# A change to a kernel

A Trainium2 kernel in raw Bass. Each change is traced through the code before it is run; then its result is given, and at the end why.

## The inputs

From the reference program:

~~~python
D_MODEL = 1024
BATCH = 1
SEQ = 256
DEPTH = 1
HEAD_DIM = 64
MIX_WIDTH = D_MODEL
ATT_HEADS = 8
GDN_HEADS = 8
ATT_WIDTH = ATT_HEADS * HEAD_DIM
GDN_WIDTH = GDN_HEADS * HEAD_DIM
MOBA_BLOCK = 256
MOBA_TOPK = 3
MOBA_QCHUNK = 32
GDN_CHUNK = 64
CONV_WIDTH = 4
D_FF = 4 * D_MODEL
REL_BUCKETS = 32
REL_MAX_EXACT = 16
REL_MAX_DIST = 128
EPS = 1e-6
IN_SIZES = [ATT_WIDTH, ATT_WIDTH, ATT_WIDTH, 3 * GDN_WIDTH, GDN_WIDTH, GDN_HEADS, GDN_HEADS]
IN_COLS = sum(IN_SIZES)
CONV_WIDTH_2 = D_MODEL
CONV_K = 3
RET_HEADS = 4
RET_QK_DIM = D_MODEL // RET_HEADS
RET_V_DIM = 2 * RET_QK_DIM
RET_QK = RET_HEADS * RET_QK_DIM
RET_V = RET_HEADS * RET_V_DIM
CHUNK = 128
ROPE_BASE = 10000.0
D_FF_2 = -(-8 * D_MODEL // (3 * 256)) * 256
IN_SIZES_2 = (CONV_WIDTH_2, CONV_WIDTH_2, CONV_WIDTH_2, RET_QK, RET_QK, RET_V, RET_V, D_MODEL, D_MODEL)
N_IN = sum(IN_SIZES_2)
_drawn_inputs = setup_inputs
def setup_inputs(seed=0):
    out = dict(first_inputs(seed))
    for name, value in second_inputs(seed + 1).items():
        if name != "x":
            out[name + "_2"] = value
    return out
def setup_inputs(seed=0):
    import zlib
    import numpy as np
    out = dict(_drawn_inputs(seed))
    spreads = {}
    factors = {'g_ret_2': 6.306, 'g_ffn_2': 3.732}
    for name, (base, spread) in spreads.items():
        noise = np.random.default_rng([zlib.crc32(name.encode()), seed]).standard_normal(out[name].shape)
        drawn = base * np.exp(spread * noise) if base else spread * noise
        out[name] = __import__('jax').numpy.asarray(drawn.astype(out[name].dtype))
    for name, factor in factors.items():
        out[name] = (out[name] * factor).astype(out[name].dtype)
    return out
~~~

## The kernel

This version passes the check below. Parts that the changes do not touch are left out, as marked.

~~~python
import math
from contextlib import ExitStack
import numpy as np
import concourse.bass as bass
from concourse import mybir
F32 = mybir.dt.float32
FR = mybir.dt.float32r
ALU = mybir.AluOpType
ACT = mybir.ActivationFunctionType
AXX = mybir.AxisListType.X
EPS = 1e-6
S = 256
# ... lines 13 to 112 left out
        self.sem, self.at, self.strict = sem, {}, False
    def begin(self, e):
        self.e, self.n, self.met, self.arrivals = e, 0, {}, {}
    def tick(self, *names):
        self.n += 1
        for name in names:
            self.at[name] = self.n
        return 1
    def mark(self, name):
        self.at[name] = self.n
    def wait_ge(self, by, name):
        value = by.at[name] if self.strict else by.at.get(name, 1)
        if value and self.met.get(by, 0) < value:
            self.met[by] = value
            self.e.wait_ge(by.sem, value)
    def wait_dma(self, sem, value=16):
# ... lines 129 to 140 left out
def cols(c):
    return slice(c * 512, c * 512 + 512)
# ... lines 143 to 150 left out
def place(k):
    c = k % 4 // 2 * 128
    return k // 4 * 2 + k % 2, slice(c, c + 128)
# ... lines 154 to 158 left out
def memory(nc, top):
    M = Memory()
    def sb(stack, name, shape, dt=F32):
        return stack.enter_context(nc.sbuf_tensor("t_" + name, shape, dt))
    M.banks = top.enter_context(nc.psum_tensor("banks", [128, 8, 512], F32))
    M.bank = [M.banks[:, i, :] for i in range(8)]
    M.raw = sb(top, "raw", [128, RR, U])
    M.wh = sb(top, "wh", [128, HR, U], FR)
    M.wl = sb(top, "wl", [128, HR, U], FR)
    M.hx = sb(top, "hx", [128, 8, 2, S], FR)
    M.hh, M.hl = M.hx[:, :, 0, :], M.hx[:, :, 1, :]
    M.x = sb(top, "x", [128, 2, D])
    M.xt = sb(top, "xt", [128, 2, D])
    M.ident = sb(top, "ident", [128, 128])
    M.small = sb(top, "small", [128, 256])
    st = M.st = sb(top, "st", [128, 128])
    M.half = sb(top, "half", [128, 128])
    hold = sb(top, "hold", [128, 2048])
    M.wbc = hold[:, 0:1024]
    M.rest = M.wbc.rearrange("p (i n) -> p i n", i=2)
    M.junk, M.junk2 = hold[:, 1024:1536], hold[:, 1536:2048]
    M.ms, M.mp, M.part, M.xpart = st[:, 0:2], st[:, 2:4], st[:, 4:8], st[:, 8:12]
    M.lg, M.sp = st[:, 16:24], st[:, 24:32]
    M.mv, M.rs = st[:, 40:44].rearrange("p (n w) -> p n w", w=2), st[:, 44:46]
# ... lines 183 to 187 left out
        M.dU = sb(p1, "dU", [128, 16, 128])
        M.AT = hold[:].rearrange("p (s n) -> p s n", n=128)
        tab = M.tab = sb(p1, "tab", [128, 10, 128])
        gs = M.gs = sb(p1, "gs", [128, 256])
        M.rbc = sb(p1, "rbc", [128, S])[:]
        cin1 = cin[:].rearrange("p a b -> p (a b)")
        cout1 = cout[:].rearrange("p a s -> p (a s)")
        M.ng8 = kb[:, 0, 0:384]
        M.xT = cout1[:, 0:8 * S]
        M.X = cin1[:, 0:1024].rearrange("p (s n) -> p s n", s=16)
        M.sq = cin1[:, 0:2048]
        M.zz = cin1[:, 2048:3072].rearrange("p (t n) -> p t n", t=2)
        M.nearby = M.xt[:].rearrange("p t (s n) -> p (t s) n", n=128)
        M.XT = M.xt[:, 0, :].rearrange("p (s n) -> p s n", n=64)
        fold = tab[:, 7:10, :].rearrange("p a n -> p (a n)")
        M.levels = [fold[:, 64 * l:64 * l + 64] for l in range(len(LEVELS))]
        M.same64, M.eye64 = fold[:, 192:256], fold[:, 256:320]
        M.kT = cout1[:, 0:1024].rearrange("p (j s) -> p j s", j=4)
        M.kq = cout1[:, 1024:3072].rearrange("p (j c w n) -> p j c w n", j=4, c=2, w=2)
        M.kd = tm[:, 0, 0:512]
        M.triu, M.nstrict, M.ones, M.near, M.same, delta, M.cap = (tab[:, i, :] for i in range(7))
        M.delta = delta[:, 0:BASE]
        M.ab = M.dU[:, 0:2, :].rearrange("p a n -> p (a n)")
        M.sa, M.eb = (gs[:, i:i + 16].rearrange("p (c h) -> p c h", c=2) for i in (0, 16))
        M.sa1, M.eb1, M.sn = gs[:, 0:16], gs[:, 16:32], gs[:, 32:48]
        M.ea, M.beta, M.graw, M.gcum = gs[:, 48:56], gs[:, 56:72], gs[:, 72:88], gs[:, 88:104]
        M.fold = gs[:, 208:224]
        M.eg, M.kdx, M.rn, M.so = gs[:, 104:120], gs[:, 120:136], gs[:, 136:168], gs[:, 176:192]
        M.ab_ = M.ng8[:, 0:128].rearrange("p (s i) -> p s i", i=BASE)
        M.xc = M.ng8[:, 128:256].rearrange("p (s i) -> p s i", i=BASE)
        M.pr = M.ng8[:, 256:384].rearrange("p (s i) -> p s i", i=BASE)
        M.co = M.sq[:, 1024:2048]
        M.Ug = [heads(kb[:, g, :]) for g in range(2)]
        M.zt = cout1[:, 0:1024].rearrange("p (c n) -> p c n", c=2)
        M.vn, M.S1 = tm[:, 1, 0:512], tm[:, 1, 512:768]
        M.o_all = M.sq[:, 0:1024].rearrange("p (c n) -> p c n", c=2)
        M.qs, M.r1 = M.sq[:, 1024:1536], M.sq[:, 1536:2048]
        M.osq = kb[:].rearrange("p c n -> p (c n)")
        with ExitStack() as pa:
            M.qT = sb(pa, "qT", [128, 4, S])
            M.kTa = sb(pa, "kTa", [128, 4, S])
            M.va = sb(pa, "va", [128, 2, 512])
            M.P = sb(pa, "P", [128, 2, 384])
            M.PT = sb(pa, "PT", [128, 2, 384])
            M.T = sb(pa, "T", [128, 2, 384])
            M.oh, M.ng = M.PT[0:32, 0, :], M.PT[0:8, 1, :]
            M.rb, M.rrow = M.va[0:32, 0, 0:8], M.va[0:8, 1, 0:384]
            def four(own, other):
                return [own[:, 0, :], own[:, 1, :], other[:, 0:384], other[:, 384:768]]
            M.wab = M.P[:, 0, 0:256]
            M.Ps, M.PTs, M.Ts = four(M.P, cin1[:, 1024:1792]), four(M.PT, cout1[:, 0:768]), four(M.T, M.xt[:, 1, :])
    with ExitStack() as p2:
        M.up = sb(p2, "up", [128, 2, 512])
        M.tail = sb(p2, "tail", [128, 2, 512])
        M.rl = sb(p2, "rl", [128, 2, 512])
        M.sqb = sb(p2, "sqb", [128, 2, 512])
        M.mh = sb(p2, "mh", [128, 6, S], FR)
        M.ml = sb(p2, "ml", [128, 6, S], FR)
# ... lines 246 to 252 stand in the diff
            M.yh = sb(pc, "yh", [128, 8, S], FR)
            M.yl = sb(pc, "yl", [128, 8, S], FR)
            M.uc = sb(pc, "uc", [128, 2, 2, S + 2])
            M.gcv = sb(pc, "gcv", [128, 2, 2, S])
            M.cv = sb(pc, "cv", [128, 2, 2, S])
# ... lines 258 to 267 stand in the diff
        M.gl_ = sb(p3, "gl_", [128, 8, S], FR)
        M.bn = sb(p3, "bn", [128, 2, 8])
    with ExitStack() as p4:
        M.gl = sb(p4, "gl", [128, 2, 512])
        M.gsum = sb(p4, "gsum", [128, 2, 512])
        M.usum = sb(p4, "usum", [128, 2, 512])
        M.gtail = sb(p4, "gtail", [128, 2, 512])
        M.utail = sb(p4, "utail", [128, 2, 512])
        M.fh = sb(p4, "fh", [128, 4, S], FR)
        M.fl = sb(p4, "fl", [128, 4, S], FR)
    return M
def build(nc, A, out):
    with ExitStack() as top:
        M = memory(nc, top)
        PE, AC, DV, PO = (Line(top.enter_context(nc.semaphore(n + "_done"))) for n in ("pe", "act", "dve", "pool"))
        raw_in = [top.enter_context(nc.semaphore(f"raw_in{i}")) for i in range(RR)]
        LD = {n: top.enter_context(nc.semaphore("in_" + n)) for n in (
            "x0", "x1", "small", "ident", "tab", "onehot", "neg", "rbT", "scr", "skew", "post_mix", "post_mlp",
            "dist", "rope", "g_final", "pre", "wab", *(f"T{h}" for h in range(8)), *(f"xT{p}" for p in range(4)),
            *(f"W{i}_{p}" for i, n in PIECES.items() for p in range(n - 1)))}
        s_out = top.enter_context(nc.semaphore("out_written"))
        at = {}
        H, W = (M.hh, M.hl), (M.wh, M.wl)
        bank, st, gs, tab, ident = M.bank, M.st, M.gs, M.tab, M.ident
        acc = [[0, 1], [2, 3]]
        TAPS = [("tap", a, 3) for a in range(8)]
        def par(name):
            a, w = SM[name]
            return M.small[:, a:a + w]
        def tensor(e):
            q = PE
            q.begin(e)
            free, turn, unit = [None] * 8, [0], [0]
            def take(tile, b=None):
                if b is None:
                    b = 4 + turn[0] % 4
                    turn[0] += 1
                at[tile] = b
                return b
            def opened(b):
                if free[b]:
                    q.wait_ge(*free[b])
            def drain(b, by, name):
                free[b] = (by, name)
            def next_unit():
                i = unit[0]
                unit[0] += 1
                return i
            def all_of(by, name):
                return lambda k: q.wait_ge(by, name)
            def transpose(o, i):
                q.wait_dma(LD["ident"])
                return e.transpose(o, i, ident[:])
# ... lines 321 to 352 left out
            def wide_unit(tile, arrived, by, name, mid=None, pair=None):
# ... lines 354 to 363 left out
                for k in range(8):
                    arrived(k)
                    for w in range(2):
                        for c in range(2):
                            wk = slice(k * 256 + c * 128, k * 256 + c * 128 + 128)
# ... lines 369 to 406 left out
            def a_pair(name, act, arrived, ks, outs, hooks={}, ahead=0):
# ... lines 408 to 415 left out
                for t, n_ in order:
# ... lines 417 to 429 left out
                    elif kk == 1 and n == 2 and c == 1:
                        m.then_inc(q.sem, q.tick(*[("unit", i0)] * t))
            def c_block(name, arrived, drains, mid=None, banks=(None, None)):
                outs = [[take((name, t), banks[t])] for t in range(2)]
                a_unit("C", (name, "first"), H, arrived, range(0, 4), outs, True, False)
                if mid:
                    mid()
                a_unit("C", name, H, arrived, range(4, 8), outs, False, True)
                for t in range(2):
                    drain(outs[t][0], *drains[t])
# ... lines 440 to 443 left out
            def between(g, drains):
# ... lines 445 to 447 left out
                for t in range(2):
# ... lines 449 to 459 left out
                    for k in range(8):
                        q.wait_ge(DV, ("lo", i0 + k // 4))
                        for n, (a, w) in enumerate(((0, 0), (0, 1), (1, 0))):
# ... lines 463 to 468 left out
                            elif n == 2 and k == 7:
# ... lines 470 to 528 left out
            for u in range(6):
# ... lines 530 to 534 left out
                elif u == 3:
# ... lines 536 to 551 left out
            c_block("z", x_in, [(AC, ("zz", t)) for t in range(2)])
# ... lines 553 to 565 left out
            def att_scores(p):
# ... lines 567 to 571 left out
                for w, b in enumerate(bs):
                    r = slice(64 * w, 64 * w + 64)
                    e.matmul(bank[b][:, 0:128], M.qT[r, p, 0:128], M.kTa[r, p, 0:128], start=True, stop=True)
                for w, b in enumerate(bs):
                    r = slice(64 * w, 64 * w + 64)
                    e.matmul(bank[b][:, 128:384], M.qT[r, p, 128:256], M.kTa[r, p, :], start=True,
                             stop=True).then_inc(q.sem, q.tick(("S", 2 * p + w)))
# ... lines 579 to 627 left out
            c_block("va", x_in, [(AC, ("va", t)) for t in range(2)], banks=(2, 3))
            q.mark("w_in read")
            def blocks(b, i, left, right):
                for a in range(2):
                    p = slice(64 * a, 64 * a + 64)
# ... lines 633 to 681 left out
            def solve(c, rhs):
                b = solved[c] = take(("v", c))
                opened(b)
                for h in range(8):
                    for a in range(2):
                        p = slice(64 * a, 64 * a + 64)
# ... lines 688 to 796 left out
            for t in range(2):
                for c in range(2):
                    drain(2 * t + c, DV, ("m", "mix2", t, c))
            between("mix2", [(AC, ("vv", 0, t)) for t in range(2)])
            q.mark("mix2")
            x_mix2 = lambda k: q.wait_ge(DV, ("xl", "mix2", 1, k))
            for i in range(4):
                wide_unit(("xc", i), x_mix2, DV, ("gcv", i))
                wide_unit(("gc", i), x_mix2, DV, ("gcs0", i), pair=0)
                wide_unit(("gb", i), x_mix2, DV, ("gbs0", i), pair=2)
            def rotate(h, w):
                wide_unit(("rot", h, w), x_mix2, DV, ("turned0", h, w))
            def scores(h):
                b = take(("sc", h), h)
                opened(b)
                q.wait_ge(PO, ("rot", h, 0))
                q.wait_ge(PO, ("rot", h, 1))
                for m_ in range(2):
                    for dk in range(2):
                        m = e.matmul(bank[b][:, m_ * S:m_ * S + S], M.kr[:, 2 * h + dk, m_ * 128:m_ * 128 + 128],
                                     M.qr[:, 2 * h + dk, :], start=dk == 0, stop=dk == 1)
                m.then_inc(q.sem, q.tick(("sc", h)))
                drain(b, DV, ("DP", h))
            for h in range(4):
                rotate(h, 0)
                rotate(h, 1)
                if h >= 1:
                    scores(h - 1)
                if h == 0:
                    for k in range(4):
                        a_unit("A", ("wa", k), (M.yh, M.yl), lambda k: q.wait_ge(DV, ("cyl", k // 2)),
                               (2 * k, 2 * k + 1), acc, k == 0, k == 3)
                    for t in range(2):
                        for c in range(2):
                            drain(2 * t + c, AC, ("ya", t, c))
            wide_unit(("g", 0, 0), x_mix2, DV, ("gsm", 0, 0))
            wide_unit(("g", 0, 1), x_mix2, DV, ("gsm", 0, 1))
            scores(3)
            q.mark("conv done")
            def turn_merged(cb):
                for p in (2 * cb, 2 * cb + 1):
                    b = take(("mt", p))
                    opened(b)
                    for t in range(2):
                        for kk in range(2):
                            k = 2 * p + kk
                            q.wait_ge(DV, ("mg", t, cb))
                            m = transpose(bank[b][:, kk * S + t * 128:kk * S + t * 128 + 128],
                                          M.xt[:, t, k * 128:k * 128 + 128])
                    m.then_inc(q.sem, q.tick(("mt", p)))
                    drain(b, DV, ("mgl", p))
            def sigmoid_block(which, cb, mid=None):
# ... lines 849 to 866 stand in the diff
                    for cb in range(2):
                        sigmoid_block(0, cb)
                else:
                    for k in range(2):
                        a_unit("A", ("wr", h, k), (M.rh, M.rlo), lambda k: q.wait_ge(DV, ("rlo", h - 1, k // 2)),
                               (2 * k, 2 * k + 1), acc, h == 1 and k == 0, False)
                for u in range(2):
                    b = take(("rtt", h, u))
                    opened(b)
                    q.wait_ge(DV, ("rt", h, 1))
                    for a in range(2):
                        for n in range(2):
                            m = transpose(bank[b][:, a * S + n * 128:a * S + n * 128 + 128],
                                          M.rt[:, n, (2 * u + a) * 128:(2 * u + a) * 128 + 128])
                    m.then_inc(q.sem, q.tick(("rtt", h, u)))
                    drain(b, DV, ("ry", h, u))
                if h == 3:
                    sigmoid_block(1, 0)
            for k in range(2):
                a_unit("A", ("wr", 4, k), (M.rh, M.rlo), lambda k: q.wait_ge(DV, ("rlo", 3, k // 2)),
                       (2 * k, 2 * k + 1), acc, False, k == 1)
            for t in range(2):
                drain(2 * t, DV, ("mg0", t))
                drain(2 * t + 1, AC, ("yr1", t))
            sigmoid_block(1, 1, lambda: turn_merged(0))
            merged = lambda k, t=0: q.wait_ge(DV, ("mgl", k // 2))
            a_unit("A", ("wo", 0), (M.gh, M.gl_), merged, (0, 1), acc, True, False)
            turn_merged(1)
            a_unit("A", ("wo", 1), (M.gh, M.gl_), merged, (2, 3), acc, False, False)
            first = {}
            for tile in ("fg", "fu"):
                turn[0] += turn[0] % 2
                first[tile] = take((tile, 0))
                take((tile, 0, 1))
            def turn_tile(t):
                for p, b in enumerate((0, 1, 2, 3) if t else (0, 1, first["fu"], first["fu"] + 1)):
                    take(("turn", "ffn", t, p), b)
                    opened(b)
                    for k in tiles_of(p):
                        q.wait_ge((DV, AC)[p // 2], ("xn", "ffn", t, p // 2))
                        m = transpose(bank[b][:, place(k)[1]], M.xt[:, t, k * 128:k * 128 + 128])
                    m.then_inc(q.sem, q.tick(("turn", "ffn", t, p)))
                    drain(b, DV, ("xl", "ffn", t, tiles_of(p)[1]))
            def added_back(t):
                for c in range(2):
                    drain(2 * t + c, DV, ("add", "ffn", t, c))
            def turn_first():
                added_back(0)
                turn_tile(0)
            a_pair("wo", (M.gh, M.gl_), merged, (4, 5, 6, 7), acc, {(1, 18): turn_first})
            added_back(1)
            q.mark("ffn")
            pairs = [(tile, first[tile], next_unit()) for tile in ("fg", "fu")]
            for t in range(2):
                ts_ = slice(t * 128, t * 128 + 128)
                for tile, b, i in pairs:
# ... lines 923 to 929 left out
                    for k in range(8):
                        q.wait_ge(DV, ("xl", "ffn", t, k))
                        for w in range(t + 1):
                            for c in range(2):
                                wk = slice(k * 256 + c * 128, k * 256 + c * 128 + 128)
# ... lines 935 to 958 left out
        def scalar(e):
# ... lines 960 to 962 left out
            def hi(upto):
                while done[0] < min(upto + 1, len(PLAN)):
# ... lines 965 to 970 left out
                    e.copy(M.wh[:, h, :], M.raw[:, r, :]).then_inc(q.sem, q.tick(("hi", i)))
# ... lines 972 to 974 left out
            def hi_piece(p, parts):
# ... lines 976 to 983 left out
                e.copy(M.wh[:, i % HR, p * n:p * n + n], M.raw[:, i % RR, p * n:p * n + n]).then_inc(
# ... lines 985 to 1009 left out
            def between(g, w, taken, dst):
# ... lines 1011 to 1028 left out
                for t in range(2):
                    q.wait_ge(PE, ("first", g, t))
                    e.copy(dst[:, t, :], bank[at["first", g, t]][:]).then_inc(q.sem, q.tick(taken(t)))
# ... lines 1032 to 1049 left out
            e.copy(M.ab, bank[at["ab"]][:, 0:S]).then_inc(q.sem, q.tick("ab"))
# ... lines 1051 to 1057 left out
            e.copy(M.rbc, bank[at["roots"]][:, 0:S]).then_inc(q.sem, q.tick("rbc"))
# ... lines 1059 to 1064 left out
            def token_major(w):
                for c in range(2):
                    b = at["tm", w, c]
                    q.wait_ge(PE, ("tm", w, c))
                    e.copy(M.tm[:, c, w * 512:w * 512 + 512], bank[b][:]).then_inc(q.sem, q.tick(("tm", w, c)))
# ... lines 1070 to 1075 left out
            for u in range(6):
# ... lines 1077 to 1080 left out
                elif u == 0:
# ... lines 1082 to 1101 left out
                elif u == 5:
# ... lines 1103 to 1125 left out
            for c in range(2):
                for w, dst in enumerate((M.kT[:, :, c * 128:c * 128 + 128], M.kq[:, :, c, 0, :], M.kq[:, :, c, 1, :])):
                    q.wait_ge(PE, ("kT", c, w))
                    e.copy(dst, quarters(bank[at["kT", c, w]][:])).then_inc(q.sem, q.tick(("kT", c, w)))
# ... lines 1130 to 1138 left out
            def att_turn(p):
                for h in (2 * p, 2 * p + 1):
# ... lines 1141 to 1143 left out
                    e.copy(M.PTs[h % 4], bank[at["Pt", h]][:, 0:384]).then_inc(q.sem, q.tick(("PT", h)))
            def att_out(p):
                q.wait_ge(PE, ("PV", p))
                q.wait_ge(PE, "w_in read")
                e.copy(M.hh[:, p, :], bank[3][:, 0:256]).then_inc(q.sem, q.tick(("oh", p)))
            for i in range(2):
                q.wait_ge(PE, ("co", i))
                e.copy(M.co[:, i * 512:i * 512 + 512], bank[i][:]).then_inc(q.sem, q.tick(("co", i)))
# ... lines 1152 to 1161 left out
            for g in range(2):
                q.wait_ge(PE, ("Xt", g))
                e.copy(M.X[:, 8 * g:8 * g + 8, :], heads(bank[at["Xt", g]][:])).then_inc(q.sem, q.tick(("X", 0, g)))
                att_exp(2 + g)
            att_out(0)
            for l in range(len(LEVELS)):
                if l:
                    for g in range(2):
                        q.wait_ge(PE, ("Xi", l, g))
                        e.copy(M.XT[:, 8 * g:8 * g + 8, :], heads(bank[at["Xi", l, g]][:])).then_inc(
# ... lines 1172 to 1175 left out
                for g in range(2):
                    q.wait_ge(PE, ("R", l, g))
                    e.copy(dst[:, 8 * g:8 * g + 8, :], heads(bank[at["R", l, g]][:])).then_inc(
# ... lines 1179 to 1185 left out
            def first_half(c):
# ... lines 1187 to 1189 left out
                e.copy(M.vn[0:64, :], bank[at["v", c]][0:64, :]).then_inc(q.sem, q.tick(("y1", c)))
            def second_half(c):
                q.wait_ge(PE, ("vm", c))
                e.copy(M.vn[64:128, :], bank[at["v", c]][64:128, :]).then_inc(q.sem, q.tick(("v", c)))
# ... lines 1194 to 1200 left out
            e.copy(M.S1, bank[at["s1"]][:, 0:256]).then_inc(q.sem, q.tick("s1"))
# ... lines 1202 to 1205 left out
            def turn_y(c):
                q.wait_ge(PE, ("ty", c))
                e.copy(M.hh[:, 4:8, c * 128:c * 128 + 128], quarters(bank[at["ty", c]][:])).then_inc(
# ... lines 1209 to 1216 left out
            hi_halves()
            next_unit()
            turn_y(1)
            between("mlp", par("pre_mlp"), lambda t: ("up", t), M.up)
            def tail(i):
                q_ = i % 2
                q.wait_ge(PE, ("f", i))
                if i >= 4:
                    q.wait_ge(DV, ("fs", i - 2))
                e.copy(halves(M.tail[:, q_, :]), both(M.banks, at["f", i], 1)).then_inc(q.sem, q.tick(("tail", i)))
            def leading(i):
                q_, r = i % 2, i % 3
                q.wait_ge(DV, ("sqb", i))
                if i >= 3:
                    q.wait_ge(PE, (("down", i - 3), 1))
                e.copy(M.mh[:, 2 * r:2 * r + 2, :].rearrange("p a s -> p (a s)"), M.sqb[:, q_, :]).then_inc(
                    q.sem, q.tick(("mh", i)))
            for i in range(2, 16):
                next_unit()
                if i == 2:
                    leading(0)
                    leading(1)
                tail(i)
                leading(i)
                next_unit()
                if i == 9:
                    q.wait_ge(DV, "sp0")
                    e.activation(M.sp, M.sp, ACT.Exp).then_inc(q.sem, q.tick("sp1"))
                    q.wait_ge(q, "sp1")
                    e.activation(M.sp, M.sp, ACT.Ln, bias=1.0).then_inc(q.sem, q.tick("sp2"))
            next_unit()
            next_unit()
            between("mix2", par("g_mix"), lambda t: ("vv", 0, t), M.vv)
            q.mark("mix2")
            q.wait_ge(PE, "mix2")
            q.wait_ge(DV, "mix2")
            rests = [0]
            def rest(tile, seen):
                s = rests[0] % 2
                rests[0] += 1
                q.wait_ge(PE, tile)
                if seen:
                    q.wait_ge(DV, seen)
                e.copy(halves(M.rest[:, s, :]), both(M.banks, at[tile], 1)).then_inc(q.sem, q.tick((tile, "rest")))
            for i in range(4):
                next_unit()
                rest(("xc", i), ("gcs", i - 1) if i else None)
                next_unit()
                rest(("gc", i), ("gbs", i - 1) if i else None)
                next_unit()
                rest(("gb", i), ("gcv", i))
                q.wait_ge(DV, ("cvg", i))
# ... lines 1269 to 1274 stand in the diff
                next_unit()
                rest(("rot", h, 1), ("turned", h - 1, 1) if h else ("gbs", 3))
                if h == 0:
                    for k in range(4):
                        next_unit()
                    for t in range(2):
# ... lines 1281 to 1286 stand in the diff
            for by in (PE, DV, PO):
                q.wait_ge(by, "conv done")
            def sigmoid_block(which, cb, slot, mid=None):
                next_unit()
                if mid:
                    mid()
                next_unit()
                for t in range(2):
                    q.wait_ge(PE, (("sg", which, cb), t))
                    if which:
                        q.wait_ge(DV, ("yag", t, 1))
                    e.activation(M.sg[:, slot, t, :], bank[at[("sg", which, cb), t]][:], ACT.Sigmoid).then_inc(
                        q.sem, q.tick(("sg", which, cb, t)))
            for h in range(4):
                if h:
                    next_unit()
                    next_unit()
# ... lines 1304 to 1310 stand in the diff
                    rest(("g", h, u), ("gsm", h - 1, u) if h else ("turned", 3, u))
                    gated = M.gt[:, 2 * u:2 * u + 2, :]
                    q.wait_ge(DV, ("gsm", h, u))
                    e.activation(gated, gated, ACT.Silu).then_inc(q.sem, q.tick(("gts", h, u)))
                if h == 0:
                    for cb in range(2):
                        sigmoid_block(0, cb, cb)
# ... lines 1318 to 1323 stand in the diff
                        q.wait_ge(PE, (("wr", h, 1), 1))
                    e.copy(M.rh[:, 2 * u:2 * u + 2, :], M.ry[:, 2 * u:2 * u + 2, :]).then_inc(
                        q.sem, q.tick(("rh", h, u)))
                if h == 3:
                    sigmoid_block(1, 0, 0)
            next_unit()
            next_unit()
            for t in range(2):
                q.wait_ge(PE, (("wr", 4, 1), t))
                q.wait_ge(PE, ("rtt", 3, 1))
                e.copy(M.rt[:, t, :], bank[2 * t + 1][:]).then_inc(q.sem, q.tick(("yr1", t)))
            def turn_merged(cb):
                for p in (2 * cb, 2 * cb + 1):
                    q.wait_ge(PE, ("mt", p))
                    e.copy(M.gh[:, 2 * p:2 * p + 2, :], halves(bank[at["mt", p]][:])).then_inc(
                        q.sem, q.tick(("mgh", p)))
            sigmoid_block(1, 1, 1, lambda: turn_merged(0))
            next_unit()
            turn_merged(1)
            next_unit()
            next_unit()
            next_unit()
            w = par("g_ffn")
            norm_x("ffn", 0)
            scale_x("ffn", 0)
            for k in range(8):
                if k in (4, 6):
                    norm_half("ffn", 1, k // 2 - 2)
                leading_of_x("ffn", 0, k, w)
            scale_x("ffn", 1)
            for k in range(8):
                leading_of_x("ffn", 1, k, w)
            q.mark("ffn")
            for by in (PE, DV, PO):
                q.wait_ge(by, "ffn")
            for i in range(11):
                q_ = i % 2
                next_unit()
                q.wait_ge(PE, ("fg", i))
                if i >= 2:
                    q.wait_ge(DV, ("fl", i - 2))
                e.copy(halves(M.gtail[:, q_, :]), both(M.banks, at["fg", i], 1)).then_inc(q.sem, q.tick(("gtail", i)))
                q.wait_ge(DV, ("gsum", i))
                e.activation(M.gl[:, q_, :], M.gsum[:, q_, :], ACT.Silu).then_inc(q.sem, q.tick(("gl", i)))
                next_unit()
                q.wait_ge(PE, ("fu", i))
                e.copy(halves(M.utail[:, q_, :]), both(M.banks, at["fu", i], 1)).then_inc(q.sem, q.tick(("utail", i)))
                q.wait_ge(DV, ("gu", i))
                if i >= 2:
                    q.wait_ge(PE, (("fdown", i - 2), 1))
                e.copy(M.fh[:, 2 * q_:2 * q_ + 2, :].rearrange("p a s -> p (a s)"), M.gl[:, q_, :]).then_inc(
                    q.sem, q.tick(("fh", i)))
# ... lines 1376 to 1386 left out
        def vector(e):
# ... lines 1388 to 1390 left out
            def lo(upto):
                while done[0] < min(upto + 1, len(PLAN)):
# ... lines 1393 to 1397 left out
                    e.tensor_tensor(M.wl[:, h, :], M.raw[:, r, :], M.wh[:, h, :].bitcast(F32),
                                    ALU.subtract).then_inc(q.sem, q.tick(("lo", i)))
# ... lines 1400 to 1402 left out
            def lo_piece(p, parts):
# ... lines 1404 to 1410 left out
                a = slice(p * n, p * n + n)
                e.tensor_tensor(M.wl[:, i % HR, a], M.raw[:, i % RR, a], M.wh[:, i % HR, a].bitcast(F32),
                                ALU.subtract).then_inc(q.sem, q.tick(("lo", i, p), *[("lo", i)] * (p == parts - 1)))
            def tt(o, a, b, op, *names):
                return e.tensor_tensor(o, a, b, op).then_inc(q.sem, q.tick(*names))
# ... lines 1416 to 1429 left out
            def trailing_of_x(g, t, ks, w):
                for k in ks:
                    p, c = place(k)
                    q.wait_ge(AC, ("xh", g, t, k))
                    stt(M.hl[:, k, t * 128:t * 128 + 128], bank[at["turn", g, t, p]][:, c], w[:, k:k + 1],
                        M.hh[:, k, t * 128:t * 128 + 128].bitcast(F32), ALU.mult, ALU.subtract, ("xl", g, t, k))
# ... lines 1436 to 1475 left out
            def trailing_of_tokens(*ks):
                for k in ks:
# ... lines 1478 to 1480 left out
                    stt(M.hl[:, k, :], M.xT[:, k * S:k * S + S], par("pre_mix")[:, k:k + 1],
                        M.hh[:, k, :].bitcast(F32), ALU.mult, ALU.subtract, ("xl", "in", k))
# ... lines 1483 to 1518 left out
            for u in range(6):
# ... lines 1520 to 1534 left out
                elif u == 5:
# ... lines 1536 to 1550 left out
                if u == 3:
# ... lines 1552 to 1555 left out
                    tt(M.kdx, bank[b][:, 16:32], M.gcum, ALU.subtract, "kdx0")
                    for g in range(4):
                        b = at["decay", g]
                        q.wait_ge(PE, ("decay", g))
                        for i in range(4):
                            s = 4 * g + i
                            stt(M.dU[:, s, :], bank[b][:, i * 128:i * 128 + 128], M.gcum[:, s:s + 1], M.cap,
                                ALU.subtract, ALU.min, ("dU", g))
# ... lines 1564 to 1606 left out
            def att_out(p):
                q.wait_ge(AC, ("oh", p))
                tt(M.hl[:, p, :], bank[3][:, 0:256], M.hh[:, p, :].bitcast(F32), ALU.subtract, ("ol", p))
# ... lines 1610 to 1676 left out
            for which, dst in enumerate((M.r1, M.qs)):
# ... lines 1678 to 1681 left out
                if which == 0:
                    q.wait_ge(q, ("onto", 0, 1))
                    q.wait_ge(PO, ("vb", 1))
                    tt(M.r1, M.tm[:, 1, 1024:1536], M.r1, ALU.subtract, "r1")
# ... lines 1686 to 1702 left out
            def turn_y(c):
                ts_ = slice(c * 128, c * 128 + 128)
                q.wait_ge(AC, ("yh", c))
                tt(M.hl[:, 4:8, ts_], quarters(bank[at["ty", c]][:]), M.hh[:, 4:8, ts_].bitcast(F32), ALU.subtract,
# ... lines 1707 to 1720 left out
            def square(i):
# ... lines 1722 to 1737 left out
                tt(M.ml[:, 2 * r:2 * r + 2, :].rearrange("p a s -> p (a s)"), M.sqb[:, q_, :],
                   M.mh[:, 2 * r:2 * r + 2, :].rearrange("p a s -> p (a s)").bitcast(F32), ALU.subtract, ("ml", i))
            dec = M.small[:, SM["dec_f"][0]:SM["dec_f"][0] + 8]
            for i in range(2, 16):
# ... lines 1742 to 1752 left out
                elif i == 10:
# ... lines 1754 to 1766 left out
                s = rests[0] % 2
                rests[0] += 1
                q.wait_ge(AC, (tile, "rest"))
                tt(o, both(M.banks, at[tile], 0), halves(M.rest[:, s, :]), ALU.add, name)
            for i in range(4):
                s = i % 2
                next_unit()
                whole(M.gcv[:, s], ("xc", i), ("gcv", i))
                next_unit()
                v = halves(M.rest[:, rests[0] % 2, :])
                whole(v, ("gc", i), ("gcs0", i))
                q.wait_ge(q, ("gcs0", i))
                q.wait_ge(PO, "uc")
                tt(M.uc[:, s, :, 1:S + 1], v, M.gcv[:, s], ALU.mult, ("uc", i), ("gcs", i))
                for k in range(3):
                    for a in range(2):
                        w = cw2[:, 2 * i + a, :]
                        if k == 0:
                            q.wait_ge(q, ("uc", i))
                            if i >= 2:
                                q.wait_ge(AC, ("cyh", i - 2))
                            ts(M.cv[:, s, a, :], M.uc[:, s, a, 0:S], w[:, 0:1], None, ALU.mult, None, ("cv", i, a, 0))
                        else:
                            q.wait_ge(q, ("cv", i, a, k - 1))
                            stt(M.cv[:, s, a, :], M.uc[:, s, a, k:k + S], w[:, k:k + 1], M.cv[:, s, a, :], ALU.mult,
                                ALU.add, ("cv", i, a, k))
                next_unit()
                v = halves(M.rest[:, rests[0] % 2, :])
                whole(v, ("gb", i), ("gbs0", i))
                q.wait_ge(q, ("gbs0", i))
                q.wait_ge(q, ("cv", i, 1, 2))
                tt(M.cv[:, s], M.cv[:, s], v, ALU.mult, ("cvg", i), ("gbs", i))
                q.wait_ge(AC, ("cyh", i))
                tt(M.yl[:, 2 * i:2 * i + 2, :], M.cv[:, s], M.yh[:, 2 * i:2 * i + 2, :].bitcast(F32), ALU.subtract,
                   ("cyl", i))
                q.wait_ge(q, "lg")
                q.wait_dma(LD["dist"])
                ts(M.Dm[:, i, :], M.dist[:, 0, :], M.lg[:, i:i + 1], None, ALU.mult, None, ("D0", i))
                q.wait_ge(q, ("D0", i))
                stt(M.Dm[:, i, :], M.dist[:, 1, :], M.lg[:, 4 + i:5 + i], M.Dm[:, i, :], ALU.mult, ALU.add, ("D1", i))
            def rotate(h, w):
                next_unit()
                v = halves(M.rest[:, rests[0] % 2, :])
                whole(v, ("rot", h, w), ("turned0", h, w))
                q.wait_ge(q, ("turned0", h, w))
                q.wait_dma(LD["rope"])
                if h:
                    q.wait_ge(PO, ("rot", h - 1, w))
                else:
                    q.wait_ge(AC, ("D", 3))
                tt(halves(M.ra[:, w, 0, :]), v, rep(M.rope[:, 0, :], 2), ALU.mult, ("ra", h, w))
                tt(halves(M.ra[:, w, 1, :]), v, rep(M.rope[:, 1, :], 2), ALU.mult, ("rb", h, w), ("turned", h, w))
            def scores(h):
# ... lines 1820 to 1825 stand in the diff
                if h >= 1:
                    scores(h - 1)
# ... lines 1828 to 1833 stand in the diff
            q.mark("conv done")
            for by in (PE, AC, PO):
                q.wait_ge(by, "conv done")
            def sigmoid_block(mid=None):
                next_unit()
                if mid:
                    mid()
                next_unit()
            for h in range(4):
# ... lines 1843 to 1848 stand in the diff
                    whole(M.gt[:, 2 * u:2 * u + 2, :], ("g", h, u), ("gsm", h, u))
                for n in range(2):
                    q.wait_ge(PE, ("rv", h, n))
                    e.bn_stats(M.bn[:, n, 0:6], bank[at["rv", h, n]][:]).then_inc(q.sem, q.tick(("bn", h, n)))
                    q.wait_ge(q, ("bn", h, n))
                    if h:
                        q.wait_ge(q, ("rt", h - 1, 1))
                    e.bn_aggr(st[:, 40 + 2 * n:42 + 2 * n], M.bn[:, n, 0:6]).then_inc(q.sem, q.tick(("mv", h, n)))
                q.wait_ge(q, ("mv", h, 1))
                ts(M.rs, M.mv[:, :, 1], EPS, None, ALU.add, None, ("rs", h))
                for n in range(2):
                    q.wait_ge(PO, ("rs", h))
                    if h:
# ... lines 1862 to 1867 stand in the diff
                        for t in range(2):
                            d = M.ya[:, t, cols(cb)]
                            q.wait_ge(AC, ("ya", 1, 1))
                            q.wait_ge(AC, ("sg", 0, cb, t))
                            tt(d, d, M.sg[:, cb, t, :], ALU.mult, ("yag", t, cb))
                else:
                    next_unit()
                    next_unit()
                for u in range(2):
                    q.wait_ge(PE, ("rtt", h, u))
                    q.wait_ge(PO, ("gt", h, 3))
                    tt(M.ry[:, 2 * u:2 * u + 2, :], halves(bank[at["rtt", h, u]][:]), M.gt[:, 2 * u:2 * u + 2, :],
                       ALU.mult, ("ry", h, u))
                    q.wait_ge(AC, ("rh", h, u))
                    if h:
                        q.wait_ge(PE, (("wr", h, 1), 1))
                    tt(M.rlo[:, 2 * u:2 * u + 2, :], M.ry[:, 2 * u:2 * u + 2, :],
                       M.rh[:, 2 * u:2 * u + 2, :].bitcast(F32), ALU.subtract, ("rlo", h, u))
                if h == 3:
                    sigmoid_block()
            next_unit()
            next_unit()
            for t in range(2):
                m = M.xt[:, t, 0:512]
                q.wait_ge(PE, (("wr", 4, 1), t))
                q.wait_ge(AC, ("sg", 1, 0, 1))
                tt(m, bank[2 * t][:], M.sg[:, 0, t, :], ALU.mult, ("mg0", t))
                q.wait_ge(q, ("mg0", t))
                tt(m, m, M.ya[:, t, 0:512], ALU.add, ("mg", t, 0))
            def turn_merged(cb):
                for p in (2 * cb, 2 * cb + 1):
                    q.wait_ge(AC, ("mgh", p))
                    tt(M.gl_[:, 2 * p:2 * p + 2, :], halves(bank[at["mt", p]][:]),
                       M.gh[:, 2 * p:2 * p + 2, :].bitcast(F32), ALU.subtract, ("mgl", p))
            sigmoid_block(lambda: turn_merged(0))
            for t in range(2):
                m = M.xt[:, t, 512:1024]
                q.wait_ge(AC, ("sg", 1, 1, t))
                tt(m, M.rt[:, t, :], M.sg[:, 1, t, :], ALU.mult, ("mg1", t))
                q.wait_ge(q, ("mg1", t))
                tt(m, m, M.ya[:, t, 512:1024], ALU.add, ("mg", t, 1))
            next_unit()
            turn_merged(1)
            next_unit()
            next_unit()
            next_unit()
            def add_back(g, name, t, between=None):
                for c in range(2):
                    d = M.x[:, t, cols(c)]
                    q.wait_ge(PE, (name, t, c))
                    tt(d, d, bank[2 * t + c][:], ALU.add, ("add", g, t, c))
                    if between and c == 0:
                        between()
            w = par("g_ffn")
            add_back("ffn", "wo", 0)
            norm_x("ffn", 0)
            scale_x("ffn", 0)
            add_back("ffn", "wo", 1, lambda: trailing_of_x("ffn", 0, range(0, 4), w))
            trailing_of_x("ffn", 0, range(4, 7), w)
            norm_x("ffn", 1)
            trailing_of_x("ffn", 0, range(7, 8), w)
            scale_x("ffn", 1)
            trailing_of_x("ffn", 1, range(8), w)
# ... lines 1931 to 1933 left out
            for i in range(11):
# ... lines 1935 to 1947 left out
                tt(M.fl[:, 2 * s:2 * s + 2, :].rearrange("p a s -> p (a s)"), M.gl[:, s, :],
                   M.fh[:, 2 * s:2 * s + 2, :].rearrange("p a s -> p (a s)").bitcast(F32), ALU.subtract, ("fl", i))
# ... lines 1950 to 1966 left out
        def gpsimd(e):
            q = PO
            q.begin(e)
            def tt(o, a, b, op, *names):
                return e.tensor_tensor(o, a, b, op).then_inc(q.sem, q.tick(*names))
# ... lines 1972 to 2046 left out
            for h in range(4):
                for w, dst in enumerate((M.qr, M.kr)):
                    va, vb = halves(M.ra[:, w, 0, :]), halves(M.ra[:, w, 1, :])
                    q.wait_ge(DV, ("rb", h, w))
                    tt(dst[:, 2 * h, :], va[:, 0], vb[:, 1], ALU.subtract, ("rot0", h, w))
# ... lines 2052 to 2071 left out
        def sync(e):
# ... lines 2073 to 2086 left out
            for p in range(4):
                a = slice(p * 2 * S, p * 2 * S + 2 * S)
# ... lines 2089 to 2103 left out
            for t in range(2):
                for by, a in ((AC, slice(0, 384)), (DV, slice(384, 1024))):
# ... lines 2106 to 2118 left out
def kernel(**inputs):
# ... lines 2120 to 2123 left out
    for i, u in enumerate(PLAN):
# ... lines 2125 to 2127 left out
        elif u[0] == "C":
# ... lines 2129 to 2161 left out
~~~

## The check

Each version is built for the chip and then run in the instruction-level simulator with its race detector on. The run must end, and the outputs must be finite and agree with the reference within bounds. A version can fail by a data race, a semaphore race, a deadlock, NaN or inf, wrong values, a read of memory that it has not written, or a refusal by the build. The simulator fills memory that was never written with NaN and refuses most reads of bytes that still belong to an earlier tile.

## Change 1, to the kernel above

~~~diff
--- before.py
+++ after.py
@@ -246,7 +246,6 @@
     with ExitStack() as p3:
         M.ya = sb(p3, "ya", [128, 2, D])
         M.Dm = sb(p3, "Dm", [128, 4, 512])
-        M.vv = sb(p3, "vv", [128, 2, 512])
         with ExitStack() as pc:
             M.qr = sb(pc, "qr", [128, 8, S])
             M.kr = sb(pc, "kr", [128, 8, S])
@@ -258,10 +257,13 @@
             M.rope = sb(pc, "rope", [128, 2, S])
             M.ra = sb(pc, "ra", [128, 2, 2, 512])
             M.dist = M.ra[:, 0, :, :]
+            M.vv = sb(pc, "vv", [128, 2, 512])
         M.gt = sb(p3, "gt", [128, 4, S])
         M.rt = sb(p3, "rt", [128, 2, 512])
         M.ry = sb(p3, "ry", [128, 4, S])
         M.rh = sb(p3, "rh", [128, 4, S], FR)
+        M.Dh, M.Dl = (sb(p3, n, [128, 2, 512], FR) for n in ("Dh", "Dl"))
+        M.vh, M.vl = (sb(p3, n, [128, 2, 512], FR) for n in ("vh", "vl"))
         M.rlo = sb(p3, "rlo", [128, 4, S], FR)
         M.sg = sb(p3, "sg", [128, 2, 2, 512])
         M.gh = sb(p3, "gh", [128, 8, S], FR)
@@ -849,18 +851,20 @@
                 c_block(("sg", which, cb), x_mix2, [(AC, ("sg", which, cb, t)) for t in range(2)], mid)
             for h in range(4):
                 if h:
-                    c_block(("vv", h), x_mix2, [(AC, ("vv", h, t)) for t in range(2)])
+                    c_block(("vv", h), x_mix2, [(DV, ("vl", h, t)) for t in range(2)])
                 for u in range(2):
                     if h:
                         wide_unit(("g", h, u), x_mix2, DV, ("gsm", h, u))
                 bs = [take(("rv", h, n), None if h else n) for n in range(2)]
                 for n, b in enumerate(bs):
                     opened(b)
-                    q.wait_ge(DV, ("DP", h))
-                    q.wait_ge(AC, ("vv", h, 1))
+                    q.wait_ge(DV, ("Dl", h))
+                    q.wait_ge(DV, ("vl", h, 1))
                     for m_ in range(2):
-                        m = e.matmul(bank[b][:], M.Dm[:, h, m_ * S + n * 128:m_ * S + n * 128 + 128], M.vv[:, m_, :],
-                                     start=m_ == 0, stop=m_ == 1)
+                        a = slice(m_ * S + n * 128, m_ * S + n * 128 + 128)
+                        e.matmul(bank[b][:], M.Dh[:, h % 2, a], M.vh[:, m_, :], start=m_ == 0, stop=False)
+                        e.matmul(bank[b][:], M.Dh[:, h % 2, a], M.vl[:, m_, :], start=False, stop=False)
+                        m = e.matmul(bank[b][:], M.Dl[:, h % 2, a], M.vh[:, m_, :], start=False, stop=m_ == 1)
                     m.then_inc(q.sem, q.tick(("rv", h, n)))
                     drain(b, DV, ("rt", h, n))
                 if h == 0:
@@ -1269,6 +1273,11 @@
                 e.copy(M.yh[:, 2 * i:2 * i + 2, :], M.cv[:, i % 2]).then_inc(q.sem, q.tick(("cyh", i)))
                 q.wait_ge(DV, ("D1", i))
                 e.activation(M.Dm[:, i, :], M.Dm[:, i, :], ACT.Exp).then_inc(q.sem, q.tick(("D", i)))
+            def leading_of_scores(h):
+                q.wait_ge(DV, ("DP", h))
+                if h >= 2:
+                    q.wait_ge(PE, ("rv", h - 2, 1))
+                e.copy(M.Dh[:, h % 2, :], M.Dm[:, h, :]).then_inc(q.sem, q.tick(("Dh", h)))
             for h in range(4):
                 next_unit()
                 rest(("rot", h, 0), ("turned", h - 1, 0) if h else ("gcs", 3))
@@ -1281,6 +1290,11 @@
                         for c in range(2):
                             q.wait_ge(PE, (("wa", 3), t))
                             e.copy(M.ya[:, t, cols(c)], bank[2 * t + c][:]).then_inc(q.sem, q.tick(("ya", t, c)))
+                elif h == 1:
+                    for t in range(2):
+                        e.copy(M.vh[:, t, :], M.vv[:, t, :]).then_inc(q.sem, q.tick(("vh", 0, t)))
+                else:
+                    leading_of_scores(h - 2)
             next_unit()
             next_unit()
             q.mark("conv done")
@@ -1304,7 +1318,7 @@
                     for t in range(2):
                         q.wait_ge(PE, (("vv", h), t))
                         q.wait_ge(PE, ("rv", h - 1, 1))
-                        e.copy(M.vv[:, t, :], bank[at[("vv", h), t]][:]).then_inc(q.sem, q.tick(("vv", h, t)))
+                        e.copy(M.vh[:, t, :], bank[at[("vv", h), t]][:]).then_inc(q.sem, q.tick(("vh", h, t)))
                 for u in range(2):
                     if h:
                         next_unit()
@@ -1318,6 +1332,8 @@
                 else:
                     next_unit()
                     next_unit()
+                if h < 2:
+                    leading_of_scores(h + 2)
                 for u in range(2):
                     q.wait_ge(DV, ("ry", h, u))
                     if h:
@@ -1820,6 +1836,9 @@
                 q.wait_ge(PE, ("sc", h))
                 q.wait_ge(AC, ("D", h))
                 stt(M.Dm[:, h, :], bank[at["sc", h]][:], 1.0 / 16, M.Dm[:, h, :], ALU.mult, ALU.mult, ("DP", h))
+            def trailing_of_scores(h):
+                q.wait_ge(AC, ("Dh", h))
+                tt(M.Dl[:, h % 2, :], M.Dm[:, h, :], M.Dh[:, h % 2, :].bitcast(F32), ALU.subtract, ("Dl", h))
             for h in range(4):
                 rotate(h, 0)
                 rotate(h, 1)
@@ -1828,6 +1847,12 @@
                 if h == 0:
                     for k in range(4):
                         next_unit()
+                elif h == 1:
+                    for t in range(2):
+                        q.wait_ge(AC, ("vh", 0, t))
+                        tt(M.vl[:, t, :], M.vv[:, t, :], M.vh[:, t, :].bitcast(F32), ALU.subtract, ("vl", 0, t))
+                else:
+                    trailing_of_scores(h - 2)
             next_unit()
             next_unit()
             scores(3)
@@ -1843,6 +1868,10 @@
                 if h:
                     next_unit()
                     next_unit()
+                    for t in range(2):
+                        q.wait_ge(AC, ("vh", h, t))
+                        tt(M.vl[:, t, :], bank[at[("vv", h), t]][:], M.vh[:, t, :].bitcast(F32), ALU.subtract,
+                           ("vl", h, t))
                 for u in range(2):
                     if h:
                         next_unit()
@@ -1862,6 +1891,8 @@
                         q.wait_ge(PE, ("rtt", h - 1, 1))
                     ts(M.rt[:, n, :], bank[at["rv", h, n]][:], M.mv[:, n, 0:1], M.rs[:, n:n + 1], ALU.subtract,
                        ALU.mult, ("rt", h, n))
+                if h < 2:
+                    trailing_of_scores(h + 2)
                 if h == 0:
                     for cb in range(2):
                         sigmoid_block()
~~~

### Trace

1. The diff, in order.
- Memory: `M.vv` moves from p3 to the end of pc. `Dh`, `Dl`, `vh`, `vl` (FR, `[128, 2, 512]`, 4096 B each) enter p3 between `rh` and `rlo`.
- Tensor: `("vv", h)` banks drain on DV `("vl", h, t)`. `rv` waits `("Dl", h)` and `("vl", h, 1)` and issues three FR products per `m_`.
- Scalar: new `leading_of_scores`; `vh` copied at rotate step h=1; `leading_of_scores(h - 2)` at steps 2 and 3; `vh` copies for h=1..3; `leading_of_scores(h + 2)` at retention steps 0 and 1.
- Vector: new `trailing_of_scores`; `vl` at rotate step 1; trailing at steps 2 and 3; `vl` after two `next_unit()` for h=1..3; `trailing_of_scores(h + 2)` after the `rt` writes for h=0, 1.

2. Addresses from the end of `Dm`, bytes per partition. pc: qr 0, kr 8192, yh 16384, yl 24576, uc 32768, gcv 36896, cv 40992, rope 45088, ra 47136, vv 55328 to 59424. p3 after pc: gt 0, rt 4096, ry 8192, rh 12288, Dh 16384, Dl 20480, vh 24576, vl 28672, rlo 32768, sg 36864, gh 45056, gl_ 53248 to 61440, bn to 61504. So Dh and Dl lie exactly on yh, and vh and vl exactly on yl. p3 ends at 16384 + 61504 = 77888; pc ends at 75808, as before. The tiles cin, cout, kb and tm of p1 are declared in left-out lines, so no exact total of p1 and pa can be formed; growth of the p3 branch peak is 2080 B.

3. Are vh and Dh written while yh or yl is still read? Their last reader is the `wa` group on PE. AC at h=0 runs `q.wait_ge(PE, (("wa", 3), t))` for both t, then at h=1 copies into `vh`. The Trainium skill states that matmuls complete in program order, so the counts cover all `wa` reads. DV's `vl` waits `("vh", 0, t)`, and `Dl` waits `("Dh", h)`, so both inherit that order. Closed.

4. Is `M.vv` complete when AC reads it at h=1? AC wrote it in `between("mix2", ...)`. Later AC waits DV `("D1", i)`, which DV issues after `q.wait_ge(AC, ("cyh", i))`, a later AC count. Completion is therefore covered by a wait, not by queue order. DV reads vv after the `vh` wait. The bytes of vv fall under `gl_`, written only after the "conv done" waits of AC and DV. Moving qr down 4096 B puts it and kr over the tail of p2 (28672 B long), but those are written by PO after rotations that follow mix2. Closed.

5. Operands. Both sides of each `rv` matmul are FR; K is 128, the stationary slice 128 columns, the moving one 512, so one bank. `start` is true only at `m_ == 0` in the first product. DV's `vl` subtraction has one PSUM input and one SBUF input, within the skill's limit of one PSUM tensor input for VectorE. AC reads the `vv` bank first, DV waits `("vh", h, t)`, and the bank drains on `("vl", h, t)`. Numerically, three products drop only the low-by-low term. Closed.

6. Slot reuse. `vh` for h waits PE `("rv", h - 1, 1)`, and `vl` follows `vh`. `Dh[:, h % 2]` for h=2 waits `("rv", 0, 1)`, for h=3 `("rv", 1, 1)`; `Dl` follows `Dh`. The last `rv` product reads `Dl` and carries the tick, so all reads are covered. Closed.

7. Conv-stage waits. AC at h=2 waits `("DP", 0)`, made by DV at h=1 from PE `sc` 0, which PE issues after rotate(1, 1). DV at h=2 waits `("Dh", 0)` after its rotations of step 2, whose `rest` copies AC made earlier. At h=3 the pair is DP 1 from DV step 2 and Dh 1. No cycle.

8. Retention h=0. Can DV pass `trailing_of_scores(2)`? DV order: `gt` sums, `rt` writes, then `trailing_of_scores(2)`, which begins `q.wait_ge(AC, ("Dh", 2))`; only afterwards the two `sigmoid_block()` calls, each with two `next_unit()`. AC order: `for cb in range(2): sigmoid_block(0, cb, cb)` first, then `leading_of_scores(2)`, which produces `("Dh", 2)`. AC's sigmoid block waits `(("sg", 0, cb), t)` on PE for cb=0 and cb=1. So DV stands before its own calls for four weight units while AC needs all four multiplied.

9. Does PE need DV for those units? `sg` is a `c_block`: two `a_unit` calls with `H` and units of the split weights; DV produces `M.wl` through `lo(upto)`, and the printed part of `between` shows such a wait as `q.wait_ge(DV, ("lo", i0 + k // 4))`. The wait inside `a_unit` is left out, but the low halves are DV's work. Let G be the unit of `g(0, 1)`, the last that DV announced, before `scores(3)`. The blocks use G+1, G+2 for cb=0 and G+3, G+4 for cb=1. PE finishes cb=1 only if DV has issued `lo` up to G+4 at the announcement of G.

10. Could the look-ahead reach four? The body of DV's `next_unit` is left out. A unit of `wide_unit` is eight k of 256 columns, 2048 FP32, 8 KiB in each of raw, wh and wl. The printed top tiles add to 43520 B and the overlay is at least 77888 B, leaving at most 91584 B of the 208 KiB that the skill calls usable: RR + 2·HR is at most 11. With at least two raw slots HR is at most 4. Slot (G+4) % 4 is the slot of G itself, so a look-ahead of four would have to wait, on announcing G, for PE to finish G. A look-ahead of HR − 1 = 3 or less stops at G+3.

11. Following that case: PE runs `rv` 0, sg cb=0 and half of cb=1, then waits for lo G+4. AC waits for sg cb=1. DV waits for `("Dh", 2)`, behind AC's wait. PE waits DV, DV waits AC, AC waits PE: no engine moves. The cycle is fixed by program order, so it occurs on every schedule.

12. Remaining place: h=1. AC reaches `leading_of_scores(3)` after two `next_unit()` with no printed PE wait between; DV waits before its own two. This is tighter than before but has less to cover. The `vl` waits for h=1..3 come after DV announced both vv units, so those progress.

13. Weighing. Memory, operands and values close. The one serious fault is the crossed order at h=0: DV's wait for `Dh` 2 precedes its conversion of the sg weights, while AC makes `Dh` 2 only after both sg blocks. A look-ahead of fewer than four whole units would not save it, and the space allows four only in the extreme arrangement. A hang at the first retention head is expected; the left-out look-ahead is the remaining doubt.

Verdict before the run: it deadlocks (chance of passing: 24 in 100).

### Result

The version deadlocked.

~~~text
DeadlockException: Deadlock detected!
simulate(): machine quiescent with 76 timeline(s) still parked — deadlock:
  core 0 I-1190: parked on SemWait { wait: SyncWait { sync_type: semaphore, id: 106, ant_name: Some("raw_in2"), wait_mode: sem_ge_imm, wait_value: Some(448), wait_reg: None }, receive_overhead_ns: 8 }
  core 0 I-233: parked on SemWait { wait: SyncWait { sync_type: semaphore, id: 102, ant_name: Some("dve_done"), wait_mode: sem_ge_imm, wait_value: Some(527), wait_reg: None }, receive_overhead_ns: 0 }
  core 0 I-2674: parked on SemWait { wait: SyncWait { sync_type: semaphore, id: 101, ant_name: Some("act_done"), wait_mode: sem_ge_imm, wait_value: Some(339), wait_reg: None }, receive_overhead_ns: 7 }
[cut]
~~~

## Trying a fix

Step 8 found it. I-2674, parked on act_done 339, is likely DV at Dh 2; I-1190 likely AC awaiting raw_in2 448 (28 loads), and I-233 likely that load's issuer awaiting dve_done 527. The cycle thus closes through raw slots, not step 11's PE. The message is cut.

~~~diff
--- before.py
+++ after.py
@@ -1892,6 +1892,4 @@
                     ts(M.rt[:, n, :], bank[at["rv", h, n]][:], M.mv[:, n, 0:1], M.rs[:, n:n + 1], ALU.subtract,
                        ALU.mult, ("rt", h, n))
-                if h < 2:
-                    trailing_of_scores(h + 2)
                 if h == 0:
                     for cb in range(2):
@@ -1905,4 +1903,6 @@
                     next_unit()
                     next_unit()
+                if h < 2:
+                    trailing_of_scores(h + 2)
                 for u in range(2):
                     q.wait_ge(PE, ("rtt", h, u))
~~~

DV now converts the sg units at h=0, and passes its two units at h=1, before it waits for Dh 2 and Dh 3, in the order in which AC makes them. Each Dl is still written before its head's rv needs it, and no bytes or operands change. A race over the moved tiles, or a value error hidden by the hang, remains possible; the printed waits argue against both. Chance of passing: 86 in 100.

The patched version passed the check.

The pass confirms that moving the call cures the hang in the simulator; the patched version was not run on a chip. The split products all remain, and no wait is added. At h=1 the call gives up its place ahead of two `next_unit()`; that half was not tested alone. "The cycle thus closes through raw slots, not step 11's PE" rests on left-out lines: if the three labels hold, the ring closes without TensorE, but the wait for the raw load and the load issuer's wait are not printed.

## Why change 1 failed

The deciding rule comes from the code: each queue waits in its program order, so a wait must not stand before work that its own producer needs first. Before the change, the vector queue's waits for `("sg", 0, cb, t)` stood behind the `sigmoid_block()` that served them, and no wait for `Dh` stood in front. A chip would hang too, since no wait in the ring can be met (not run).

The trace in hindsight. The verdict was right, and step 8 decided it. Steps 9 to 11 rested on left-out lines, namely the wait in `a_unit` and the look-ahead. The result settles step 10's doubt: the look-ahead did not save the order. Step 11 closed the ring through TensorE and the sg banks; the message also shows a parked wait for a raw load, which that ring omits. If that wait is the scalar conversion's, the scalar engine stood at a raw load, and step 11's "AC waits for sg cb=1" is not where it stopped. Where TensorE stopped stays open. The same order at h=1, in step 12, was not reached separately (not run); the patched version moves that call too.

To carry over. When a new cross-engine wait is put into a queue, check whether its producer stands behind work that needs something this queue issues only after the wait. Where that something is the conversion of streamed weights, follow both the consumer of the weights and the refill of the raw slots.
